# A change to a kernel

A Trainium2 kernel in raw Bass. Each change is traced through the code before it is run; then its result is given, and at the end why.

## The inputs

From the reference program:

~~~python
D_MODEL = 1024
BATCH = 1
SEQ = 256
DEPTH = 2
N_MIXERS = 2
MLA_HEADS = 8
MLA_Q_RANK = 384
MLA_KV_RANK = 256
MLA_NOPE_DIM = 128
MLA_ROPE_DIM = 64
MLA_V_DIM = 128
ROPE_THETA = 10000.0
MOBA_HEADS = 8
MOBA_HEAD_DIM = D_MODEL // MOBA_HEADS
MOBA_BLOCK = 256
MOBA_TOP_K = 3
REL_BUCKETS = 32
REL_MAX_DISTANCE = 1024
D_FF = 4 * D_MODEL
Q_BLOCK = 128
RMS_EPS = 1e-6
N_MLA_LAYERS = (DEPTH + 1) // 2
N_MOBA_LAYERS = DEPTH // 2
DEPTH_2 = 1
GRID_W = 64
CTX_LEN = 256
EPS = 1e-6
NA_HEADS = 8
HEAD_DIM = 64
NA_WIDTH = NA_HEADS * HEAD_DIM
NA_ROWS = 8
NA_COLS = 16
SSD_HEADS = 8
SSD_HEAD_DIM = 64
SSD_WIDTH = SSD_HEADS * SSD_HEAD_DIM
SSD_GROUPS = 2
SSD_STATE = 128
SSD_CONV = 3
SSD_CHUNK = 128
GN = SSD_GROUPS * SSD_STATE
XBC_WIDTH = SSD_WIDTH + 2 * GN
MIX_WIDTH = NA_WIDTH + SSD_WIDTH
IN_WIDTH = 3 * NA_WIDTH + SSD_WIDTH + XBC_WIDTH + 2 * SSD_HEADS
D_FF_2 = 2816
FFN_CONV = 3
_drawn_inputs = setup_inputs
def setup_inputs(seed=0):
    out = dict(first_inputs(seed))
    for name, value in second_inputs(seed + 1).items():
        if name != "x":
            out[name + "_2"] = value
    return out
def setup_inputs(seed=0):
    import zlib
    import numpy as np
    out = dict(_drawn_inputs(seed))
    spreads = {}
    factors = {'mla_q_a_norm': 5.154,
     'mla_kv_a_norm': 3.461,
     'mla_q_nope_norm': 5.835,
     'mla_q_rope_norm': 8.0,
     'mla_k_nope_norm': 7.248,
     'mla_k_rope_norm': 8.0,
     'moba_q_norm': 8.0,
     'moba_k_norm': 8.0,
     'ctx_2': 5.284,
     'ada_b_2': 4.563,
     'norm1_w_2': 3.671,
     'rpb_2': 8.0,
     'ssd_conv_b_2': 57.518,
     'a_log_2': 3.469,
     'ssd_d_2': 64.0,
     'ssd_norm_w_2': 5.502,
     'norm2_w_2': 3.37,
     'ffn_conv_b_2': 35.345}
    for name, (base, spread) in spreads.items():
        noise = np.random.default_rng([zlib.crc32(name.encode()), seed]).standard_normal(out[name].shape)
        drawn = base * np.exp(spread * noise) if base else spread * noise
        out[name] = __import__('jax').numpy.asarray(drawn.astype(out[name].dtype))
    for name, factor in factors.items():
        out[name] = (out[name] * factor).astype(out[name].dtype)
    return out
~~~

## The kernel

This version passes the check below. Parts that the changes do not touch are left out, as marked.

~~~python
import math
from contextlib import ExitStack
import numpy as np
import concourse.bass as bass
from concourse import mybir
F32 = mybir.dt.float32
F32R = mybir.dt.float32r
I32 = mybir.dt.int32
ALU = mybir.AluOpType
ACT = mybir.ActivationFunctionType
AX = mybir.AxisListType
P = 128
T = 256
D = 1024
KD = D // P
EPS = 1e-6
H = 8
QR, KVR, NOPE, ROPE, VD = 384, 256, 128, 64, 128
FF = 4096
BUCKETS = 32
# ... lines 21 to 24 left out
NEG = -1e30
SLOT = 2048
# ... lines 27 to 35 stand in the diff
        out[name] = at
        at += n
    out[None] = at
    return out
CA, RA, KA = starts(COLS), starts(ROWS), starts(CONSTS)
# ... lines 41 to 44 left out
def alternate(steps):
    seq = [(0, 0), (0, 1), (1, 0)]
    for s in range(1, steps):
# ... lines 48 to 54 stand in the diff
def plan():
    small, at = {}, 0
    for name, n in SMALL:
        small[name] = at
# ... lines 59 to 89 left out
MLPS = {"mlp0": "d0", "mlp1": "d1"}
GC, GU, RELEASED, SU = plan()
# ... lines 92 to 104 left out
def window_order():
# ... lines 106 to 114 left out
    for kind, i in seq:
        if kind != "O":
            units[(kind, i)] = n
            n += 1
    return seq, units
def spread(ap, at, n):
# ... lines 121 to 128 stand in the diff
        def sem(name):
            return stack.enter_context(nc.semaphore(name))
        raw = sbuf("raw", [P, 2, SLOT])
        split = sbuf("split", [P, 2, 2, SLOT], F32R)
        acts = sbuf("acts", [P, 2, 2, 2048], F32R)
        x = sbuf("x", [P, 2, D])
        work = sbuf("work", [P, 6144])
        bias = sbuf("bias", [P, 4096])
        gates = sbuf("gates", [P, 2, D])
        arena = sbuf("arena", [P, 14336])
        cols = sbuf("cols", [P, CA[None]])
        rows = sbuf("rows", [P, RA[None]])
        consts = sbuf("consts", [P, KA[None]])
# ... lines 142 to 148 stand in the diff
        sc = sbuf("sc", [P, 2, 8])
        ps = [stack.enter_context(nc.psum_tensor(f"bank{i}", [P, 512], F32)) for i in range(8)]
        def col(name, a=0, n=None):
            n = COLS[name] - a if n is None else n
            return cols[:, CA[name] + a:CA[name] + a + n]
        def row(name, a=0, n=None):
            n = ROWS[name] - a if n is None else n
            return rows[:, RA[name] + a:RA[name] + a + n]
        def const(name, a=0, n=None):
            n = CONSTS[name] - a if n is None else n
            return consts[:, KA[name] + a:KA[name] + a + n]
# ... lines 160 to 169 left out
        ident = const("ident")
        q0 = view(arena, 0, 2, H * 192)
        kv = view(arena, 3072, 2, H * 256)
        qnT = view(arena, 7168, H, T)
        knT = view(arena, 9216, H, T)
        qpT = view(arena, 11264, 4, T)
# ... lines 176 to 182 stand in the diff
        relu_t = view(arena, 0, 2, 512)
        square_t = view(arena, 1024, 2, 512)
        ctx = view(work, 0, 2, D)
        nqk = view(arena, 0, 2, 2 * NA)
# ... lines 187 to 201 left out
        select = arena[0:16, 0:2048]
# ... lines 203 to 206 left out
        gact = view(arena, 1024, 2, T)
        prod_t = view(arena, 2048, 2, T)
# ... lines 209 to 220 stand in the diff
        def act_pair(which, k, a, n):
            return tuple(acts[:, which, p, k * T + a:k * T + a + n] for p in range(2))
        x_in_sb = sem("x_loaded")
        ctx_in_sb = sem("ctx_loaded")
        params_in, consts_in_sb = sem("params_loaded"), sem("consts_loaded")
        select_in_sb = sem("select_loaded")
        rpb_loaded = sem("rpb_loaded")
        w_loaded = [sem(f"w_loaded{i}") for i in range(2)]
        hi_ready, lo_ready = sem("w_hi_ready"), sem("w_lo_ready")
        gemm_ready, down_used = sem("gemm_ready"), sem("chunk_used")
        out_hi, hidden_hi, glu_taps = sem("head_out_hi_ready"), sem("hidden_hi_ready"), sem("glu_outer_taps")
        down_loaded = [sem(f"glu_down_loaded{i}") for i in range(2)]
# ... lines 233 to 239 stand in the diff
        dve_step, pool_step = sem("dve_step"), sem("pool_step")
        normed = sem("rows_normed")
        x_normed = [sem(f"x_normed{t}") for t in range(2)]
        x_added, x_sq = sem("gated_product_added"), sem("x_squares_summed")
        latents_normed, heads_normed = sem("latents_normed"), sem("heads_normed")
        sq_ready, sq_used = sem("squares_ready"), sem("squares_used")
        angles, rotations = sem("angles_ready"), sem("rotations_ready")
        max_ready, exp_done, probs_ready = sem("max_ready"), sem("exp_done"), sem("probs_ready")
        silu_c, squared = sem("silu_c"), sem("relu_squared")
        ada_in = [sem(f"ada_in{i}") for i in range(2)]
        ada_used, ctx_terms = sem("ada_used"), sem("ctx_terms")
        means_ready, roots_ready = sem("means_ready"), sem("roots_ready")
        conv_mid, conv_act = sem("conv_centre"), sem("conv_activated")
        sp_abs, sp_exp, sp_u, sp_ln = (sem("softplus_" + n) for n in ("abs", "exp", "one_plus", "ln"))
        a_exp, dA_ready, ecum_ready = sem("a_exp"), sem("dA_ready"), sem("exp_cum")
        xw_ready, seg_exp = sem("xw_ready"), sem("seg_exp")
        w_mat, y_used, nqk_ready = sem("mask_matrix_ready"), sem("mask_matrix_used"), sem("nqk_rotated")
        glu_mid, glu_act = sem("glu_centre"), sem("glu_activated")
        out_ready, stored = sem("out_ready"), sem("stored")
        def gbank(u):
            return ps[u % 4]
        def sbank(u):
            return ps[4 + u % 4]
        def gemm_out(eng, u, i=None):
            eng.wait_ge(gemm_ready, u + 1 if i is None else 4 * i + (u + 1))
        def gemm_gone(eng, u):
            eng.wait_ge(gemm_free[u % 4], u // 4 + 1)
        def small_out(eng, u):
            eng.wait_ge(small_ready, u + 1)
        def small_gone(eng, u):
            eng.wait_ge(small_free[u % 4], u // 4 + 1)
# ... lines 271 to 273 left out
            def step(self, ins):
                ins.then_inc(self.sem, 1)
                self.n += 1
            def settle(self):
                self.eng.wait_ge(self.sem, self.n + self.turn)
# ... lines 279 to 285 left out
        def released(eng, c, i=None, per=0):
            kind, value = RELEASED[c]
# ... lines 288 to 301 left out
        def _(sp):
            sp.dma_start(x[:, :, :], x_in).then_inc(x_in_sb, 16)
            def load(name, j, i=None, pitch=0):
                c = GC[name] + j
                w, at = weights[name], j
# ... lines 307 to 348 left out
            def load_down(step, i=None):
                if i is not None or step >= 2:
                    sp.wait_ge(down_lo, step - 1 if i is None else 4 * i + (step - 1))
# ... lines 352 to 374 left out
        def _(pool):
            pool.memset(half[:, :], -0.5).then_inc(pool_step, 1)
            pool.wait_ge(pool_step, 1)
            def roots(first, last):
                for n in range(first, last):
# ... lines 380 to 402 stand in the diff
            roots(7, 9)
            for n in range(8):
# ... lines 405 to 407 left out
                pool.dma_start(bias[:, 2048 * u:2048 * u + 2048], weights["ada"][n + 2]).then_inc(ada_in[u], 16)
                acc, t = part[:, 12 + n // 2, :], [ctx_term(n, kk) for kk in range(4)]
                sums = [(t[0], t[0], t[1]), (t[2], t[2], t[3])] + ([(t[0], t[0], t[2]), (acc, acc, t[0])] if n % 2
                                                                   else [(acc, t[0], t[2])])
                for m, (dst, a, b) in enumerate(sums):
                    if m > 1:
                        pool.wait_ge(pool_step, CTX0 + 7 * (n // 2) + 3 * (n % 2) + m)
                    pool.tensor_tensor(dst, a, b, ALU.add).then_inc(pool_step, 1)
# ... lines 416 to 422 left out
        def _(pe):
            def small_start(u):
                if u >= 4:
                    pe.wait_ge(small_free[u % 4], u // 4)
            def gemm_start(u, i=None):
                if u >= 4:
                    pe.wait_ge(gemm_free[u % 4], u // 4 if i is None else i + u // 4)
            def weights_in(c, i=None, pitch=0):
                pe.wait_ge(lo_ready, c + 1 if i is None else pitch * i + (c + 1))
# ... lines 432 to 452 left out
            def rows_units(c, u, kts, width, piece, lhs, group=1, i=None, pitch=0):
                pieces = range(0, width, piece)
                for g in range(group):
                    weights_in(c + g, i, pitch)
                    w = slot(c + g, kts, width)
                    for m, a in enumerate(pieces):
                        for t in range(len(lhs)):
                            n = u + len(lhs) * m + t
                            if g == 0:
                                gemm_start(n, i)
                            for k in range(kts):
                                ins = product(gbank(n)[:, 0:piece], lhs[t](kts * g + k),
                                              tuple(p[:, k, a:a + piece] for p in w),
                                              g == 0 and k == 0, g == group - 1 and k == kts - 1)
                            if g == group - 1:
                                ins.then_inc(gemm_ready, 1)
                    if g < group - 1:
                        ins.then_inc(down_used, 1)
            def rows_gemm(name, chunks, kts, width, piece, lhs, group=1):
                per = len(lhs) * (width // piece)
                for j in range(0, chunks, group):
                    rows_units(GC[name] + j, GU[name] + per * (j // group), kts, width, piece, lhs, group)
            def rows_of(which, kts=0):
                return [lambda k, t=t: act_pair(which, kts + k, t * P, P) for t in range(2)]
# ... lines 477 to 484 left out
            def mlp(name, steps, tiles, turns, after=None):
                c0, u0, d0 = GC[name], GU[name], SU[MLPS[name]]
                seq = alternate(steps)
                def up(n, s, i=None):
                    weights_in(c0 + n, i, 8)
                    cols_unit(c0 + n, u0 + s, (0, 1), (0, 0), i)
                def down(n, s, i=None):
                    weights_in(c0 + n, i, 8)
                    pe.wait_ge(act_lo, LO0[name] + s + 1 if i is None else 4 * i + (LO0[name] + s + 1))
                    w = slot(c0 + n, tiles, D)
                    for half_ in range(2):
                        for t in range(2):
                            for k in range(tiles):
                                kt = (s % 2) * 2 + k
                                ins = product(sbank(d0 + 2 * half_ + t)[:, :], act_pair(1, kt, t * P, P),
                                              tuple(p[:, k, 512 * half_:512 * half_ + 512] for p in w),
                                              i is None and s == 0 and k == 0,
                                              i is None and s == steps - 1 and k == tiles - 1)
                            if i is None and s == steps - 1:
                                ins.then_inc(small_ready, 1)
                    if i is not None or s < steps - 1:
                        ins.then_inc(down_used, 1)
                for n in range(3):
                    if n == 2:
                        for u in range(d0, d0 + 4):
                            small_start(u)
                    (down if seq[n][0] else up)(n, seq[n][1])
                with pe.Fori(0, turns) as i:
                    for n in range(3, 11):
                        (down if seq[n][0] else up)(n, seq[n][1], i)
                for n in range(3 + 8 * turns, len(seq)):
# ... lines 516 to 521 stand in the diff
                    if kind == "S":
                        small_start(u)
                        scores(u, h)
                    elif kind == "P":
# ... lines 526 to 528 left out
                    else:
                        small_gone(pe, SU[name] + unit_c[("P", h)])
                        small_start(u)
                        pt = att[:, 2048 + 1024 * (h % 2):2048 + 1024 * (h % 2) + 384]
# ... lines 533 to 542 stand in the diff
                                    for a, f in enumerate(fs) for t in range(2)])
            for n in range(3):
                small_gone(pe, SU["cT"] + n)
            rows_gemm("mla_uq", 4, 3, 384, 384, rows_of(1))
# ... lines 547 to 561 left out
            def scores0(u, h):
# ... lines 563 to 567 left out
                pe.matmul(b[:, T:384], qpT[a:a + 64, h // 2, 0:P], kpT[a:a + 64, 0:P], start=False, stop=True)\
                    .then_inc(small_ready, 1)
# ... lines 570 to 794 left out
            d0 = SU["d2"]
# ... lines 796 to 798 left out
            def down(s, i=None):
                pe.wait_ge(act_lo, LO0["glu"] + s + 1 if i is None else 4 * i + (LO0["glu"] + s + 1))
                pe.wait_ge(down_lo, s + 1 if i is None else 4 * i + (s + 1))
                at = 2 * (s % 2)
                for half_ in range(2):
                    for t in range(2):
# ... lines 805 to 807 left out
                        if i is None and s == KF2 - 1:
                            ins.then_inc(small_ready, 1)
# ... lines 810 to 816 left out
            with pe.Fori(0, 5) as i:
                for s in range(1, 5):
                    up(s + 1, i)
                    down(s, i)
# ... lines 821 to 829 stand in the diff
                    return act.activation(out_, in_, ACT.Copy)
                return act.activation(out_, in_, ACT.Copy, scale=scale)
            def split_hi(c, i=None, pitch=0):
                loads = 16 * (c // 2 + 1)
                act.wait_ge(w_loaded[c % 2], loads if i is None else 8 * pitch * i + loads)
                n = chunk_width(c)
                copy(split[:, c % 2, 0, 0:n], raw[:, c % 2, 0:n]).then_inc(hi_ready, 1)
# ... lines 837 to 841 left out
            def empty(u, dst, n=512, scale=None, a=0):
                gemm_out(act, u)
                src = gbank(u)[:, a:a + n]
                copy(dst, src, scale).then_inc(gemm_free[u % 4], 1)
            def small_empty(u, dst, n=512, scale=None):
                small_out(act, u)
                copy(dst, sbank(u)[:, 0:n], scale).then_inc(small_free[u % 4], 1)
# ... lines 849 to 852 left out
            def pair_empty(u, dst, scale=None):
                small_out(act, u)
                copy(dst, halves(u), scale).then_inc(small_free[u % 4], 1)
# ... lines 856 to 871 left out
            def norm_second_tile(root):
                act.wait_ge(roots_ready, root)
                copy(xn[:, 1, :], x[:, 1, :], stat[:, 1:2]).then_inc(x_normed[1], 1)
# ... lines 875 to 880 left out
            def mlp(name, steps, turns, hidden, beside=None, peel=0):
                c0, seq = GC[name], alternate(steps)
                def chunk(n, i=None):
                    used(c0 + n, i, 8)
                    if not seq[n][0]:
                        hidden(seq[n][1], i)
                    if beside:
                        beside(n, i)
                for n in range(3 + 8 * peel):
                    chunk(n)
                with act.Fori(peel, turns) as i:
                    for n in range(3, 11):
# ... lines 893 to 912 stand in the diff
                    k = 2 * n + f
                    ins = copy(acts[:, 1, 0, k * T:(k + 1) * T], sbank(SU["cT"] + n)[:, f * T:(f + 1) * T],
                               col("c_norm", k, 1))
                ins.then_inc(act_hi, 1)
            used(GC["mla_in"] + 3)
            n = 0
            for name, dst, each, per in (("mla_uq", q0, 192, 2), ("mla_ukv", kv, 256, 4)):
                for m in range(8):
                    u, t, p = GU[name] + m, m % 2, m // 2
                    if m % per == 0 and (name, m) != ("mla_ukv", 4):
# ... lines 923 to 928 left out
                    sq = att[:, 512 * (n % 2):512 * (n % 2) + 2 * w].rearrange("p (a b) -> p a b", a=2)
                    act.activation(sq, src, ACT.Square).then_inc(sq_ready, 1)
                    copy(dst[:, t, 2 * each * p:2 * each * (p + 1)], gbank(u)[:, 0:2 * each])\
                        .then_inc(gemm_free[u % 4], 1)
                    n += 1
            small_empty(SU["kpe"], kpT, T)
            for n in range(4):
                pair_empty(SU["qn"] + n, pair(qnT, n), col("q_nope"))
            for n in range(4):
                pair_empty(SU["kn"] + n, pair(knT, n), col("k_nope"))
            for n in range(2):
                pair_empty(SU["qp"] + n, pair(qpT, n))
            used(GC["mla_ukv"] + 1)
            def causal_attention(name, count):
                def probabilities(h):
                    b = h % 2
                    act.wait_ge(max_ready, count + h + 1)
                    for tile, a, n in ((1, 0, 256), (0, 256, 128)):
                        ins = act.activation(att[:, 1024 + 512 * b + a:1024 + 512 * b + a + n],
                                             att[:, 512 * b + a:512 * b + a + n], ACT.Exp,
                                             bias=stat[:, 56 + 2 * b + tile:57 + 2 * b + tile],
# ... lines 950 to 954 left out
                def head_out(h):
                    u = SU[name] + unit_c[("O", h)]
                    small_out(act, u)
                    copy(acts[:, 1, 0, h * T:(h + 1) * T], sbank(u)[:, 0:T]).then_inc(out_hi, 1)
                for h in range(H + 2):
                    if h < H:
                        probabilities(h)
                    if h >= 2:
# ... lines 963 to 983 stand in the diff
                    act.activation(relu_t[:, s % 2, :], gbank(u)[:, :], ACT.Relu).then_inc(gemm_free[u % 4], 1)
                    act.wait_ge(gemm_free[u % 4], u // 4 + 1 if i is None else i + (u // 4 + 1))
                    hi = acts[:, 1, 0, 512 * (s % 2):512 * (s % 2) + 512]
                    if name == "mlp0":
                        act.activation(hi, relu_t[:, s % 2, :], ACT.Square).then_inc(hidden_hi, 1)
                        return
                    act.activation(square_t[:, s % 2, :], relu_t[:, s % 2, :], ACT.Square).then_inc(squared, 1)
                    act.wait_ge(squared, s + 1 if i is None else 4 * i + (s + 1))
                    copy(hi, square_t[:, s % 2, :]).then_inc(hidden_hi, 1)
                mlp(name, 16, 3, hidden, beside, peel)
            project_to_x("mla_o")
# ... lines 995 to 1007 stand in the diff
                    used(c0 + j, i, 4)
# ... lines 1009 to 1058 left out
            for j in range(4):
# ... lines 1060 to 1062 left out
                for n in (2 * j, 2 * j + 1):
                    u, y, m = conv_units[n]
                    gemm_out(act, u)
                    act.activation(y, gbank(u)[:, 0:m], ACT.Identity, scale=col("conv_w", 3 * n + 1, 1),
                                   bias=col("conv_b", n, 1)).then_inc(conv_mid, 1)
# ... lines 1068 to 1103 left out
            for i in range(2 * H + 1):
                if i < 2 * H:
                    u = SU["na"] + unit_w[("S", i)]
                    act.wait_ge(max_ready, 2 * H + i + 1)
                    act.activation(att[:, 1024 + 512 * (i % 2):1536 + 512 * (i % 2)], sbank(u)[:, :], ACT.Exp,
                                   bias=stat[:, 56 + i % 2:57 + i % 2], accum_out=stat[:, 60 + i % 2:61 + i % 2])\
# ... lines 1110 to 1158 left out
        def _(v):
            st = Steps(v, dve_step)
            step, settle = st.step, st.settle
            roots = []
# ... lines 1163 to 1228 left out
            def scaled_lo(name, n, k0, tiles, gain, hi):
                u = SU[name] + n
                v.wait_ge(act_hi, hi)
                for a in range(tiles):
                    at = (k0 + a) * T
# ... lines 1234 to 1239 left out
            def add_units(units, ns, small=False, gate=None):
# ... lines 1241 to 1253 left out
                if gate is not None:
                    for n in ns:
                        half, t = n // 2, n % 2
                        dst = x[:, t, 512 * half:512 * (half + 1)]
                        v.tensor_tensor(dst, dst, att[:, 512 * n:512 * (n + 1)], ALU.add).then_inc(x_added, 1)
# ... lines 1259 to 1265 left out
            def mlp(name, steps, turns, per, hidden, beside=None, peel=0, after=None):
                c0, seq = GC[name], alternate(steps)
                def chunk(n, i=None):
                    used(c0 + n, i, 8)
                    if not seq[n][0]:
                        hidden(seq[n][1], i)
                    if beside:
                        beside(n, i)
                for n in range(3 + 8 * peel):
                    chunk(n)
                with v.Fori(peel, turns) as i:
                    st.enter(i, per, peel)
                    for n in range(3, 11):
                        chunk(n, i)
                st.leave(turns - peel)
                for n in range(3 + 8 * turns, len(seq) - 1):
# ... lines 1282 to 1295 stand in the diff
                step(v.tensor_scalar(ang[:, 32 * t:32 * t + 32], const("inv_freq"), posf[:, t:t + 1], None, ALU.mult))
            settle()
            step(v.tensor_scalar(turns, ang, 1.0 / (2 * math.pi), MAGIC, ALU.mult, ALU.add))
# ... lines 1299 to 1308 left out
            step(v.tensor_scalar(sines, ang, pi32, -pi32, ALU.min, ALU.max))
            settle()
            step(v.scalar_tensor_tensor(cosines, sines, -1.0, sines, ALU.mult, ALU.min))
# ... lines 1312 to 1317 stand in the diff
            for s_, (a, n) in enumerate(widths):
                for t in range(2):
# ... lines 1320 to 1332 left out
                step(v.scalar_tensor_tensor(kp[t], kp[t], stat[:, 6 + t:7 + t], row("k_rope"), ALU.mult, ALU.mult))
# ... lines 1334 to 1349 left out
            for n in range(16):
# ... lines 1351 to 1365 left out
                at = (8 if n < 8 else 40) + 8 * t + 2 * p
# ... lines 1367 to 1376 left out
            qp = qh[:, :, NOPE:192]
            step(v.tensor_tensor(qp, qp, spread(stat[:, 24:40], 1, ROPE), ALU.mult))
            settle()
            step(v.tensor_tensor(qp, qp, spread(row("q_rope"), 0, 16), ALU.mult))
# ... lines 1381 to 1397 left out
            def causal_attention(name, scale, bias_of, count):
# ... lines 1399 to 1418 left out
                def head_lo(h):
                    u = SU[name] + unit_c[("O", h)]
                    v.wait_ge(out_hi, count + h + 1)
                    v.tensor_tensor(acts[:, 1, 1, h * T:(h + 1) * T], sbank(u)[:, 0:T],
                                    acts[:, 1, 0, h * T:(h + 1) * T].bitcast(F32), ALU.subtract)\
                        .then_inc(small_free[u % 4], 1)
# ... lines 1425 to 1436 left out
            def square_relu(name):
                def hidden(s, i=None):
                    u, b = GU[name] + s, s % 2
                    if name == "mlp0":
                        v.wait_ge(gemm_free[u % 4], u // 4 + 1 if i is None else i + (u // 4 + 1))
                        step(v.tensor_tensor(square_t[:, b, :], relu_t[:, b, :], relu_t[:, b, :], ALU.mult))
                        settle()
                    v.wait_ge(hidden_hi, HID0[name] + s + 1 if i is None else 4 * i + (HID0[name] + s + 1))
                    v.tensor_tensor(acts[:, 1, 1, 512 * b:512 * b + 512], square_t[:, b, :],
# ... lines 1446 to 1481 stand in the diff
                    for m in range(j - 1, j + 1) if j % 2 else ():
                        v.wait_ge(sq_ready, 4 * i + (17 + m))
                        sq = att[:, 512 * (m % 2):512 * (m % 2) + 512].rearrange("p (a b) -> p a b", a=4)
                        v.tensor_reduce(stat[:, bass.ds(8 * i + (8 + 16 * (m % 2) + 4 * (m // 2)), 4)], sq, AX.X,
                                        ALU.add).then_inc(sq_used, 1)
# ... lines 1487 to 1491 left out
            for t in range(2):
                used(GC["qkv"] + 9 + t)
                qk = qkv[:, t, 0:2 * D].rearrange("p (h d) -> p h d", d=P)
                ins = v.tensor_tensor(qk, qk, spread(stat[:, 8 + 16 * t:24 + 16 * t], 1, P), ALU.mult)
                if t:
                    ins.then_inc(heads_normed, 1)
# ... lines 1498 to 1504 stand in the diff
            cols_out("m1", col("mlp_norm", 8, 8))
            used(GC["moba_o"] + 3)
# ... lines 1507 to 1509 left out
            def ada_half(n, i=None):
# ... lines 1511 to 1513 left out
                chunk, half_ = (n - 3) // 2, (n - 3) % 2
                v.wait_ge(ada_in[half_], 64 * k + 16 * (chunk + 1))
# ... lines 1516 to 1613 left out
            grid = const("grid")
# ... lines 1615 to 1664 left out
            for g in range(2):
# ... lines 1666 to 1668 left out
                upto, since = const("upto", 0, P), const("since", P, P)
# ... lines 1670 to 1746 left out
                step(v.tensor_tensor(heads(yrow[:, t, :]), heads(xsr[:, t, :]), spread(row("ssd_d"), 1, 64), ALU.mult))
# ... lines 1748 to 1820 left out
def t5_thresholds():
    n = np.arange(1, 4096)
    exact = BUCKETS // 2
    large = exact + (np.log(n.astype(np.float32) / np.float32(exact)) / np.float32(math.log(1024 / exact))
                     * np.float32(BUCKETS - exact)).astype(np.int32)
    bucket = np.where(n < exact, n, np.minimum(large, BUCKETS - 1))
    return np.array([0] + [n[bucket >= b][0] for b in range(1, BUCKETS)], np.float32)
def constants():
    i = np.arange(P)
    upto = (i[:, None] <= i[None, :]).astype(np.float32)
    one = np.ones((P, P), np.float32)
    c = np.zeros((P, KA[None]), np.float32)
    def put(name, a):
        c[:, KA[name]:KA[name] + CONSTS[name]] = a
# ... lines 1835 to 1842 left out
    tok = np.arange(T)
    freqs = np.float32(10000.0) ** (-np.arange(16, dtype=np.float32) / np.float32(16))
    ang = np.concatenate([(tok // 64).astype(np.float32)[:, None] * freqs, (tok % 64).astype(np.float32)[:, None] * freqs], 1)
# ... lines 1846 to 1852 stand in the diff
def kernel(**inputs):
    import concourse.bacc as bacc
# ... lines 1855 to 1864 left out
    def mlp(layer):
        parts = (chunks(g["mlp_w_in"][layer], KD, 256), chunks(g["mlp_w_out"][layer], 2, D))
        return np.stack([parts[down][step] for down, step in alternate(FF // 256)])
    ada = g["ada_w_2"][0].reshape(2, 4, P, 12, 512).transpose(3, 0, 2, 1, 4).reshape(24, P, 2048)
    weights = {
# ... lines 1870 to 1881 left out
    col = {
# ... lines 1883 to 1890 left out
        "fconv_w": g["ffn_conv_w_2"][0].reshape(3, KF2, P).transpose(2, 1, 0).reshape(P, 3 * KF2),
        "fconv_b": tiles(g["ffn_conv_b_2"]), "ssd_norm": tiles(g["ssd_norm_w_2"]),
# ... lines 1893 to 1899 stand in the diff
    wide = np.full((H, 15, 64 + 127), NEG, np.float32)
    wide[:, :, 48:79] = rpb
    col_start = np.clip(np.arange(64) - 8, 0, 48)
# ... lines 1903 to 1905 left out
        per_w[w, :, :, a:a + 16] = wide[:, :, 63 - w + a:63 - w + a + 16]
    rpb_l = np.empty((2, 64, 2, H, 4, 64), np.float32)
# ... lines 1908 to 1920 stand in the diff
    nc = bacc.Bacc("TRN2", target_bir_lowering=False, num_devices=1)
    arrays = {}
    def dram(name, a):
        arrays[name] = a
# ... lines 1925 to 1934 stand in the diff
~~~

## The check

Each version is built for the chip and then run in the instruction-level simulator with its race detector on. The run must end, and the outputs must be finite and agree with the reference within bounds. A version can fail by a data race, a semaphore race, a deadlock, NaN or inf, wrong values, a read of memory that it has not written, or a refusal by the build. The simulator fills memory that was never written with NaN and refuses most reads of bytes that still belong to an earlier tile.

## Change 1, to the kernel above

~~~diff
--- before.py
+++ after.py
@@ -27,9 +27,10 @@
 MAGIC = 12582912.0
 COLS = dict(attn_norm=16, mlp_norm=16, c_norm=5, q_nope=1, k_nope=1, moba_q=1, moba_k=1, norm1=8, norm2=8,
             ada_cols=32, conv_w=24, conv_b=8, fconv_w=3 * KF2, fconv_b=KF2, ssd_norm=4, c=8, c_ctx=8)
-ROWS = dict(q_rope=ROPE, k_rope=ROPE, table=BUCKETS * H, dt_bias=16, a_log=16, ssd_d=8)
-CONSTS = dict(ident=128, upto=256, since=256, after=128, before=128, ones=128, causal=384, grid=128, inv_freq=32,
-              thresholds=32)
+ROWS = dict(q_rope=ROPE, k_rope=ROPE, dt_bias=16, a_log=16, ssd_d=8)
+CONSTS = dict(ident=128, upto=256, since=256, after=128, before=128, ones=128, causal=384, grid=128, inv_freq=32)
+T5ROWS = 8
+T5N = T5ROWS * 384
 def starts(sizes):
     at, out = 0, {}
     for name, n in sizes.items():
@@ -48,7 +49,7 @@
         seq += [(0, s + 1)] if s + 1 < steps else []
         seq.append((1, s))
     return seq
-SMALL = [("h0", 4), ("cT", 3), ("kpe", 1), ("qn", 4), ("kn", 4), ("qp", 2), ("att0", 24), ("m0", 4), ("d0", 4),
+SMALL = [("t5a", 6), ("h0", 4), ("t5b", 18), ("cT", 3), ("kpe", 1), ("qn", 4), ("kn", 4), ("qp", 2), ("att0", 24), ("m0", 4), ("d0", 4),
          ("h1", 4), ("q1", 4), ("k1", 4), ("att1", 24), ("m1", 4), ("d1", 4), ("hx", 4), ("dtrow", 1),
          ("cum", 1), ("cumcol", 1), ("later", 1), ("xsrow", 5), ("state", 2), ("cb", 2),
          ("nq", 2), ("nk", 2), ("na", 32), ("seg", 8), ("yoff", 4), ("yT", 2), ("m2", 4), ("d2", 4)]
@@ -121,8 +122,8 @@
     dims = [list(x) for x in ap.ap]
     dims.insert(1 + at, [0, n])
     return bass.AP(ap.tensor, ap.offset, dims)
-def program(nc, weights, x_in, ctx_in, cols_in, rows_in, consts_in, select_in, pos_col_in, pos_row_in, rpb_in, gates_dram,
-            final_dram, out):
+def program(nc, weights, x_in, ctx_in, cols_in, rows_in, consts_in, select_in, pos_col_in, t5_pos_in, t5_cols_in, rpb_in, gates_dram,
+            final_dram, t5_dram, out):
     with ExitStack() as stack:
         def sbuf(name, shape, dt=F32):
             return stack.enter_context(nc.sbuf_tensor(name, shape, dt))
@@ -142,7 +143,9 @@
         stat = sbuf("stat", [P, 384])
         half = sbuf("half", [P, 48])
         posc = sbuf("posc", [P, 2], I32)
-        posr = sbuf("posr", [P, T], I32)
+        post = sbuf("post", [P, 448], I32)
+        t5c = sbuf("t5c", [P, 66])
+        t5w = sbuf("t5w", [P, 2, 32], F32R)
         posf = sbuf("posf", [P, 2])
         rot = sbuf("rot", [P, 2, 2, 32])
         adac = sbuf("adac", [P, 80])
@@ -176,7 +179,7 @@
         kpT = view(arena, 12288, T)
         kpe2 = view(arena, 12544, 2, 128)
         proj = view(arena, 7168, 2, 704)
-        dist, deltas = bias[:, 3072:3456], bias[:, 3840:4096]
+        posb, t5d = bias[:, 3072:3520], bias[:, 3776:3808]
         qkv = view(arena, 0, 2, 3 * D)
         q1T = view(arena, 6144, H, T)
         k1T = view(arena, 8192, H, T)
@@ -209,12 +212,12 @@
         final = arena[:, 8192:8192 + D]
         raw_down = view(arena, 4096, 2, D)
         split_down = acts[:, 1, :, 1024:2048]
-        def above(b):
-            return bias[:, 3456:3840] if b % 2 else arena[:, 12032:12416]
-        def t5_term(b, h):
-            at = 8192 + 384 * (5 * (b % 2) + h - 3)
-            return arena[:, at:at + 384]
-        CTX0 = 5 * (BUCKETS - 1) + 1
+        def t5_ind(b):
+            return acts[:, 1, :, :].rearrange("p a b -> p (a b)")[:, 0:T5N]
+        def t5_rows(b):
+            at = 8576 if b % 2 else 0
+            return arena[0:32, at:at + T5N]
+        CTX0 = 1
         def ctx_term(n, kk):
             at = (12288 if n % 2 else 2048) + 512 * kk
             return arena[:, at:at + 512]
@@ -233,7 +236,9 @@
         down_hi, down_lo, glu_used = sem("glu_down_hi"), sem("glu_down_lo"), sem("glu_down_used")
         act_hi, act_lo = sem("activation_hi_ready"), sem("activation_lo_ready")
         final_in, gates_in = sem("final_loaded"), sem("gates_loaded")
-        t5_start, t5_above, t5_terms = sem("t5_started"), sem("t5_above"), sem("t5_terms")
+        t5_pos_sb, t5_inds, t5_evicted = sem("t5_params_loaded"), sem("t5_indicators"), sem("t5_evicted")
+        t5_stored = [sem(f"t5_rows_stored{i}") for i in range(2)]
+        t5_bias_in = sem("t5_bias_loaded")
         gemm_free = [sem(f"gemm_free{i}") for i in range(4)]
         small_ready = sem("small_ready")
         small_free = [sem(f"small_free{i}") for i in range(4)]
@@ -380,23 +385,7 @@
                     a, b = ROOTS[n]
                     pool.wait_ge(means_ready, n + 1)
                     pool.tensor_tensor(stat[:, a:b], stat[:, a:b], half[:, 0:b - a], ALU.pow).then_inc(roots_ready, 1)
-            roots(0, 5)
-            pool.wait_ge(t5_start, 1)
-            def add_terms(b, i=None):
-                pool.wait_ge(t5_terms, b if i is None else 2 * i + b)
-                for h in range(3, H):
-                    acc = bias[:, 384 * h:384 * (h + 1)]
-                    pool.tensor_tensor(acc, acc, t5_term(b, h), ALU.add).then_inc(pool_step, 1)
-            with pool.Fori(0, (BUCKETS - 4) // 2) as i:
-                add_terms(1, i)
-                pool.wait_ge(pool_step, 10 * i + 6)
-                add_terms(2, i)
-                pool.wait_ge(pool_step, 10 * i + 11)
-            roots(5, 6)
-            for b in range(BUCKETS - 3, BUCKETS):
-                add_terms(b)
-                pool.wait_ge(pool_step, 5 * b + 1)
-            roots(6, 7)
+            roots(0, 7)
             pool.wait_ge(small_ready, SU["att1"] + 24)
             for j in range(2):
                 pool.dma_start(bias[:, 2048 * j:2048 * j + 2048], weights["ada"][j]).then_inc(ada_in[j], 16)
@@ -516,6 +505,14 @@
                     (down if seq[n][0] else up)(n, seq[n][1])
                     if after:
                         after(n)
+            def t5_products(b):
+                pe.wait_ge(t5_inds, b + 1)
+                for n in range(6):
+                    u = SU["t5b"] + 6 * (b - 1) + n if b else SU["t5a"] + n
+                    ind = t5_ind(b)[:, 512 * n:512 * (n + 1)]
+                    small_start(u)
+                    pe.matmul(sbank(u)[0:32, :], t5w[:, 0, :], ind, start=True, stop=False)
+                    pe.matmul(sbank(u)[0:32, :], t5w[:, 1, :], ind, start=False, stop=True).then_inc(small_ready, 1)
             def causal_attention(name, scores, value, count):
                 for kind, h in seq_c:
                     u = SU[name] + unit_c[(kind, h)]
@@ -533,10 +530,14 @@
                         pe.matmul(sbank(u)[:, 0:T], value(0, h), pt[:, 0:T], start=True, stop=False)
                         pe.matmul(sbank(u)[:, P:T], value(1, h), pt[:, T:384], start=False, stop=True)\
                             .then_inc(small_ready, 1)
+            t5_products(0)
             pe.wait_ge(consts_in_sb, 16)
             rows_to_cols("h0")
             pe.wait_ge(act_lo, LO["h0"])
-            rows_gemm("mla_in", 4, 4, 352, 352, rows_of(0), 2)
+            for j in range(2):
+                rows_units(GC["mla_in"] + 2 * j, GU["mla_in"] + 2 * j, 4, 352, 352, rows_of(0), 2)
+                t5_products(1 + j)
+            t5_products(3)
             pe.wait_ge(latents_normed, 1)
             for n, fs in enumerate(((0, 1), (2, 3), (4,))):
                 flip(SU["cT"] + n, [(T * a + P * t, proj[:, t, f * P:(f + 1) * P])
@@ -821,9 +822,11 @@
             down(KF2 - 1)
         @block.scalar
         def _(act):
+            act.dma_start(post[:, :], t5_pos_in).then_inc(t5_pos_sb, 16)
+            act.dma_start(t5c[:, :], t5_cols_in).then_inc(t5_pos_sb, 16)
             act.dma_start(consts[:, :], consts_in).then_inc(consts_in_sb, 16)
             for dst, src in ((cols[:, :], cols_in), (rows[:, :], rows_in),
-                             (posc[:, :], pos_col_in), (posr[:, :], pos_row_in)):
+                             (posc[:, :], pos_col_in)):
                 act.dma_start(dst, src).then_inc(params_in, 16)
             def copy(out_, in_, scale=None):
                 if scale is None:
@@ -893,20 +896,40 @@
                         chunk(n, i)
                 for n in range(3 + 8 * turns, len(seq) - 1):
                     chunk(n)
+            def t5_evict(b):
+                for n in range(6):
+                    u = SU["t5b"] + 6 * (b - 1) + n if b else SU["t5a"] + n
+                    small_out(act, u)
+                    if b >= 2 and n == 0:
+                        act.wait_ge(t5_stored[b % 2], 16 * (b // 2))
+                    act.activation(t5_rows(b)[:, 512 * n:512 * (n + 1)], sbank(u)[0:32, :], ACT.Identity,
+                                   bias=t5c[0:32, 65:66]).then_inc(small_free[u % 4], 1)
+            def t5_store(b):
+                for n in range(6):
+                    small_gone(act, SU["t5b"] + 6 * (b - 1) + n if b else SU["t5a"] + n)
+                act.dma_start(t5_dram[:, T5N * b:T5N * (b + 1)], t5_rows(b)).then_inc(t5_stored[b % 2], 16)
+            act.wait_ge(t5_pos_sb, 32)
+            t5_evict(0)
             split_hi(0)
             split_hi(1)
+            t5_store(0)
             cols_hi("h0")
-            act.wait_ge(params_in, 64)
+            act.wait_ge(params_in, 48)
             act.activation(sc[:, :, :], col("c", 0, 16).rearrange("p (a b) -> p a b", a=2), ACT.Silu)\
                 .then_inc(silu_c, 1)
             act.wait_ge(angles, 1)
-            act.activation(rot[:, :, :, :].rearrange("p a b c -> p (a b c)"), bias[:, 128:256], ACT.Sin)\
+            act.activation(rot[:, :, :, :].rearrange("p a b c -> p (a b c)"), bias[:, 3648:3776], ACT.Sin)\
                 .then_inc(rotations, 1)
             for n in range(4):
                 if n < 3:
                     used(GC["mla_in"] + n)
                 for t in range(2 * (n % 2)):
                     empty(GU["mla_in"] + n - 1 + t, proj[:, t, 352 * (n // 2):352 * (n // 2) + 352], 352)
+                if n % 2:
+                    t5_evict(1 + n // 2)
+                    t5_store(1 + n // 2)
+            t5_evict(3)
+            t5_store(3)
             for n, fs in enumerate((2, 2, 1)):
                 small_out(act, SU["cT"] + n)
                 for f in range(fs):
@@ -963,21 +986,16 @@
                         head_out(h - 2)
                     if 1 <= h <= H:
                         transposed(h - 1)
+            for n in range(2):
+                act.wait_ge(t5_stored[n], 32)
+            for g in range(4):
+                act.dma_start(bias[32 * g:32 * g + 32, 0:3072].rearrange("p (h c) -> p h c", h=H),
+                              t5_dram[8 * g:8 * g + 8, :].rearrange("h (r c) -> r h c", c=384))\
+                    .then_inc(t5_bias_in, 16)
             causal_attention("att0", 0)
             def all_used(name, n):
                 for j in range(n):
                     used(GC[name] + j)
-            def t5_terms_of(n, i=None):
-                b = n - 1
-                if b < 1:
-                    return
-                k = 0 if i is None else i
-                act.wait_ge(t5_above, 8 * k + b)
-                if b >= 2:
-                    act.wait_ge(pool_step, 40 * k + (5 * (b - 2) + 1))
-                for h in range(3, H):
-                    ins = copy(t5_term(b, h), above(b), deltas[:, bass.ds(8 * H * k + (H * b + h), 1)])
-                ins.then_inc(t5_terms, 1)
             def square_relu(name, beside=None, peel=0):
                 def hidden(s, i=None):
                     u = GU[name] + s
@@ -995,13 +1013,11 @@
             norm_second_tile(5)
             cols_hi("m0")
             used(GC["mla_o"] + 3)
-            square_relu("mlp0", t5_terms_of)
+            square_relu("mlp0")
             x_squares(SU["d0"], range(4), True)
             norm_second_tile(6)
             cols_hi("h1")
             used(GC["mlp0"] + 31)
-            t5_terms_of(BUCKETS - 1)
-            t5_terms_of(BUCKETS)
             c0, u0 = GC["qkv"], GU["qkv"]
             with act.Fori(0, 2) as i:
                 for j in range(4):
@@ -1282,14 +1298,36 @@
                     chunk(n)
                     if after:
                         after(n)
+            def t5_indicator(b):
+                if b:
+                    v.wait_ge(small_ready, SU["t5b"] + 6 * (b - 1) if b > 1 else SU["t5a"] + 6)
+                ind = t5_ind(b).rearrange("p (r c) -> p r c", c=384)
+                for half_, a, n in ((1, 0, 256), (0, 256, 128)):
+                    q = posb[:, 384 + 32 * half_ + T5ROWS * b:384 + 32 * half_ + T5ROWS * (b + 1)]
+                    ins = v.scalar_tensor_tensor(ind[:, :, a:a + n], spread(q, 1, n), t5c[:, 64:65],
+                                                 spread(posb[:, a:a + n], 0, T5ROWS), ALU.subtract, ALU.is_ge)
+                    if half_:
+                        step(ins)
+                    else:
+                        ins.then_inc(t5_inds, 1)
+            v.wait_ge(t5_pos_sb, 32)
+            step(v.tensor_copy(posb, post[:, :]))
+            step(v.tensor_tensor(t5d, t5c[:, 0:32], t5c[:, 32:64], ALU.subtract))
+            settle()
+            step(v.tensor_copy(t5w[:, 0, :], t5d))
+            settle()
+            step(v.tensor_tensor(t5w[:, 1, :], t5d, t5w[:, 0, :].bitcast(F32), ALU.subtract))
+            settle()
+            t5_indicator(0)
             v.wait_ge(x_in_sb, 16)
             norm_rows(x, xn, xn)
-            v.wait_ge(params_in, 64)
+            v.wait_ge(params_in, 48)
             v.wait_ge(consts_in_sb, 16)
             split_lo(0)
             cols_out("h0", col("attn_norm", 0, 8))
             split_lo(1)
-            ang, turns, cosines, sines = (bias[:, a:a + 64] for a in (0, 64, 128, 192))
+            t5_indicator(1)
+            ang, turns, cosines, sines = (bias[:, a:a + 64] for a in (3520, 3584, 3648, 3712))
             step(v.tensor_copy(posf[:, :], posc[:, :]))
             settle()
             for t in range(2):
@@ -1312,6 +1350,8 @@
             settle()
             v.tensor_scalar(cosines, cosines, math.pi / 2, None, ALU.add).then_inc(angles, 1)
             all_used("mla_in", 3)
+            t5_indicator(2)
+            t5_indicator(3)
             for u in range(4):
                 gemm_gone(v, GU["mla_in"] + u)
             widths = ((0, QR), (QR, KVR), (QR + KVR, ROPE))
@@ -1446,36 +1486,11 @@
                                     acts[:, 1, 0, 512 * b:512 * b + 512].bitcast(F32), ALU.subtract)\
                         .then_inc(act_lo, 1)
                 return hidden
-            table = row("table")
-            step(v.tensor_scalar(dist[:, 0:256], posr[:, :], -1.0, posf[:, 1:2], ALU.mult, ALU.add))
-            step(v.tensor_scalar(dist[:, 256:384], posr[:, 0:P], -1.0, posf[:, 0:1], ALU.mult, ALU.add))
-            step(v.tensor_tensor(deltas[:, H:], table[:, H:], table[:, 0:-H], ALU.subtract))
-            for h in range(H):
-                ins = v.tensor_scalar(bias[:, 384 * h:384 * h + 384], const("causal"), table[:, h:h + 1], None, ALU.add)
-                if h < H - 1:
-                    step(ins)
-            ins.then_inc(t5_start, 1)
-            v.wait_ge(t5_start, 1)
-            def bucket_step(b, i=None):
-                if b == 0:
-                    return
-                k = 0 if i is None else i
-                settle()
-                if b > 2:
-                    v.wait_ge(t5_terms, 8 * k + (b - 2))
-                v.tensor_scalar(above(b), dist, const("thresholds")[:, bass.ds(8 * k + b, 1)], None, ALU.is_ge)\
-                    .then_inc(t5_above, 1)
-                v.wait_ge(t5_above, 8 * k + b)
-                for h in range(3):
-                    acc = bias[:, 384 * h:384 * h + 384]
-                    step(v.scalar_tensor_tensor(acc, above(b), deltas[:, bass.ds(8 * H * k + (H * b + h), 1)], acc,
-                                                ALU.mult, ALU.add))
-            mlp("mlp0", 16, 3, 28, square_relu("mlp0"), bucket_step)
+            mlp("mlp0", 16, 3, 4, square_relu("mlp0"))
             add_units(SU["d0"], range(4), small=True)
             norm_x(2)
             cols_out("h1", col("attn_norm", 8, 8))
             used(GC["mlp0"] + 31)
-            bucket_step(BUCKETS - 1)
             with v.Fori(0, 2) as i:
                 for j in range(4):
                     used(GC["qkv"] + j, i, 4)
@@ -1498,7 +1513,7 @@
                 else:
                     step(ins)
             used(GC["qkv"] + 11)
-            v.wait_ge(pool_step, 5 * (BUCKETS - 1) + 1)
+            v.wait_ge(t5_bias_in, 64)
             causal_attention("att1", 1.0 / math.sqrt(P), lambda h: bias[:, 384 * h:384 * h + 384], H)
             project_to_x("moba_o")
             norm_x(3)
@@ -1846,7 +1861,6 @@
     grid = np.stack([np.cos(ang), np.sin(ang)], 1)
     put("grid", grid.reshape(2, P, 64).transpose(1, 0, 2).reshape(P, 128))
     put("inv_freq", np.float32(10000.0) ** (-np.arange(0, 64, 2, dtype=np.float32) / np.float32(64)))
-    put("thresholds", t5_thresholds())
     select = np.zeros((16, 16, P), np.float32)
     select[np.arange(16), np.arange(16)] = 1.0
     return c, select.reshape(16, 16 * P)
@@ -1893,7 +1907,7 @@
         "c": tiles(g["c_2"]), "c_ctx": tiles(g["c_ctx_2"]),
     }
     row = {
-        "q_rope": g["mla_q_rope_norm"], "k_rope": g["mla_k_rope_norm"], "table": g["rel_bias_table"],
+        "q_rope": g["mla_q_rope_norm"], "k_rope": g["mla_k_rope_norm"],
         "dt_bias": g["dt_bias_2"], "a_log": g["a_log_2"], "ssd_d": g["ssd_d_2"],
     }
     rpb = g["rpb_2"][0]
@@ -1908,13 +1922,29 @@
     for r in range(4):
         rpb_l[r % 2, :, r // 2] = per_w[:, :, 7 - r:11 - r, :]
     consts, select = constants()
+    table, pos = g["rel_bias_table"], g["positions"].reshape(T)
+    t5_cols = np.zeros((4, BUCKETS, 66), np.float32)
+    t5_pos = np.empty((4, BUCKETS, 448), np.int32)
+    t5_pos[:, :, :384] = np.concatenate([pos, pos[:P]])
+    t5_pos[:, BUCKETS - 1, :384] = -np.concatenate([np.arange(T), np.arange(P)])
+    t5_cols[:, :, 64] = np.append(t5_thresholds()[1:], 1.0)
+    for q in range(4):
+        t5_cols[q, :BUCKETS - 1, 8 * q:8 * q + 8] = table[1:]
+        t5_cols[q, :BUCKETS - 1, 32 + 8 * q:40 + 8 * q] = table[:-1]
+        t5_cols[q, BUCKETS - 1, 8 * q:8 * q + 8] = NEG
+        for m in range(2):
+            at = P * m + 32 * q
+            t5_pos[q, :, 384 + 32 * m:416 + 32 * m] = pos[at:at + 32]
+            t5_pos[q, BUCKETS - 1, 384 + 32 * m:416 + 32 * m] = -np.arange(at, at + 32)
+    t5_cols[0, :, 65] = np.tile(table[0], 4)
     rows_tiled = lambda a: np.ascontiguousarray(a.reshape(2, P, D).transpose(1, 0, 2))
     data = {
         "x": rows_tiled(g["x"][0]), "ctx": rows_tiled(g["ctx_2"][0]),
         "cols": np.ascontiguousarray(np.concatenate([col[k] for k in COLS], 1)),
         "rows": np.concatenate([row[k].reshape(-1) for k in ROWS])[None],
         "consts": consts, "select": select,
-        "pos_col": np.ascontiguousarray(g["positions"].reshape(2, P).T), "pos_row": g["positions"].reshape(1, T),
+        "pos_col": np.ascontiguousarray(g["positions"].reshape(2, P).T), "t5_pos": t5_pos.reshape(P, 448),
+        "t5_cols": t5_cols.reshape(P, 66),
         "rpb": np.ascontiguousarray(rpb_l.reshape(P, 4096)),
         "gates": np.ascontiguousarray(ada_b[[2, 5]].reshape(1, 2 * D)), "final": g["final_norm_w_2"].reshape(1, D),
     }
@@ -1925,10 +1955,11 @@
         return nc.dram_tensor(name, a.shape, mybir.dt.from_np(a.dtype), kind="ExternalInput").ap()
     w_aps = {k: dram("w_" + k, a) for k, a in weights.items()}
     d = {k: dram("in_" + k, a) for k, a in data.items()}
-    for k in ("rows", "pos_row", "gates", "final"):
+    for k in ("rows", "gates", "final"):
         d[k] = bass.AP(d[k].tensor, 0, [[0, P], [1, data[k].shape[1]]])
     out = nc.dram_tensor("out", (P, 2, D), F32, kind="ExternalOutput").ap()
-    program(nc, w_aps, d["x"], d["ctx"], d["cols"], d["rows"], d["consts"], d["select"], d["pos_col"], d["pos_row"],
-            d["rpb"], d["gates"], d["final"], out)
+    t5_dram = nc.dram_tensor("t5_rows", (32, 4 * T5N), F32, kind="Internal").ap()
+    program(nc, w_aps, d["x"], d["ctx"], d["cols"], d["rows"], d["consts"], d["select"], d["pos_col"],
+            d["t5_pos"], d["t5_cols"], d["rpb"], d["gates"], d["final"], t5_dram, out)
     got = run(nc, [arrays], core_ids=[0]).results[0]["out"]
     return np.ascontiguousarray(got.reshape(P, 2, D).transpose(1, 0, 2).reshape(1, T, D))
~~~

### Trace

1. The hunks in order.
 - Constants: `table` leaves ROWS and `thresholds` leaves CONSTS; `T5N` = 8·384 = 3072.
 - `SMALL`: `t5a` (6 units) goes before `h0`, `t5b` (18) after it.
 - Buffers: `posr` goes; `post` [128,448] I32, `t5c` [128,66] and `t5w` [128,2,32] F32R come; `posb`, `t5d` sit in `bias`; `t5_ind` is in `acts[:,1]`; `t5_rows` is in `arena[0:32]`.
 - Semaphores: `t5_pos_sb`, `t5_inds`, `t5_evicted`, two `t5_stored`, `t5_bias_in`.
 - Pool: the bucket additions go; `CTX0` becomes 1.
 - PE: `t5_products(0..3)` around `h0` and `mla_in`.
 - ACT: parameter DMAs, `t5_evict`, `t5_store`, four loads into `bias`; the term copies go.
 - DVE: `t5_indicator(0..3)` replaces `bucket_step`; angles move to columns 3520 to 3776; `per` goes from 28 to 4.
 - Host: `t5_pos`, `t5_cols`, and the DRAM tensor `t5_rows` of [32, 12288].

2. Unit numbers. `t5a` is 0..5, `h0` 6..9, `t5b` 10..27, `cT` starts at 28. Does PE issue in that order? It runs `t5_products(0)`, `rows_to_cols("h0")`, then gemm pair 0, products 1 (10..15), gemm pair 1, products 2 (16..21), products 3 (22..27). It does. Later units shift by 24, a multiple of 4, so their banks are unchanged. `rows_units(GC+2*j, GU+2*j)` repeats what `rows_gemm` did with group 2: `per` is 2 and j//group is 0, 1.

3. Indicator reuse. `t5_indicator(b)` waits on `small_ready` at 6 for b=1, 10+6=16 for b=2, 22 for b=3. Those are the counts at which products 0, 1, 2 have ended, so PE has finished reading `t5_ind`. The later ACT writes of `acts[:,1,0,...]` for `cT` follow `t5_evict(3)`, whose `small_out` reaches 28. Closed.

4. Could the new interleaving deadlock? Units 4 and 5 need the frees of 0 and 1 from ACT's `t5_evict(0)`, which precedes ACT's weight splits and needs only indicator 0, DVE's first work after the parameters. Unit 10 needs unit 6 freed by DVE's `cols_out("h0", ...)`. DVE issues indicator 1 before the angles; ACT waits for the angles, then `used` twice and two `empty` calls, then `t5_evict(1)`, which lets unit 14 start. PE goes on to gemm pair 1, which releases DVE's `all_used("mla_in", 3)`. Indicator 2 at 16 then follows, products 2, evict 2; indicator 3 at 22, products 3, evict 3. No cycle appears in the printed lines.

5. Arithmetic and layout. `scalar_tensor_tensor` gives (q − threshold) ≥ k, that is, distance ≥ threshold. Row 31 holds negated indices and threshold 1: −i−1 ≥ −j marks j > i, the masked keys, with weight `NEG`. The two F32R products use the high part and its remainder. Output partition 8q+h, column 3072b+384r+c stands for query 32q+8b+r. The load for g takes rows 8g..8g+7, splits 12288 as 32×384 and writes partitions 32g..32g+31. The host's `t5_cols[q, :, 8q:8q+8]` agrees. Column 65 gives partitions 0..31 `table[0]` four times. The values agree with the removed code.

6. Operands. Each matmul writes 32 partitions by 512 fp32, one bank. ACT reads PSUM and writes SBUF; the DMA source is SBUF, as the Trainium skill's PSUM page requires, since DMA cannot reach PSUM. `t5w` and `t5d` are written before `t5_inds` rises. SBUF grows by 1792+264+256−1024−1024−128 = 136 bytes per partition; small.

7. Counts of removed blocks. `mlp0`'s loop now has one `step` in each of 4 hidden stages, so `per`=4; the earlier 28 was 4 plus 8·3. Pool has one `pool_step` increment left before the context terms, the memset, so `CTX0`=1. `params_in` has three DMAs, 48. `t5_pos_sb` has two DMAs with one wait at the full 32; `t5_bias_in` four with 64. Closed.

8. `bias` regions. `posb` is 3072..3520, angles 3520..3776, `t5d` 3776..3808. The loads write 0..3072, so they touch none of these. ACT waits on both `t5_stored` at 32 before those loads, so the DRAM write comes before the DRAM read. Closed.

9. Reuse of `t5_rows`. Slot 0 is `arena[0:32, 0:3072]`, slot 1 is `arena[0:32, 8576:11648]`. `t5_evict(2)` waits `t5_stored[0]` ≥ 16 and `t5_evict(3)` waits `t5_stored[1]` ≥ 16, so stores 0 and 1 have finished reading before the slots are rewritten. Each store waits on `small_gone` for its six units, so the activations have landed. Within the new code the buffers are guarded. Slot 1 begins where `proj` ends: 7168+2·704 = 8576. Closed on that side. The place of `xn` is left out.

10. Who next writes slots 0 and 1 after stores 2 and 3? `q0 = view(arena, 0, 2, H * 192)` covers columns 0..3072, exactly slot 0. `knT = view(arena, 9216, H, T)` covers 9216..11264 and `qpT` begins at 11264, both inside slot 1's range. ACT issues `t5_store(2)` at n=3, then `t5_evict(3)`, `t5_store(3)`, the `cT` copies, and then `copy(dst[:, t, 2 * each * p:2 * each * (p + 1)], gbank(u)...)` with `dst` = `q0`. Its first write takes `arena[:, 0:384]`, including partitions 0..31, which store 2 reads.

11. Does anything order store 2's read before that write? Store 2 raises `t5_stored[0]` from 16 to 32. Every wait on it: `t5_evict` at 16·(b//2), which for b=2 and b=3 is 16; and the pair `act.wait_ge(t5_stored[n], 32)`, placed just before `causal_attention("att0", 0)`, after all of `q0`, `kv`, `qnT`, `knT`, `qpT`. Is the issue order on ACT enough? No: the Trainium skill's DMA page has transfers run on SDMA engines and gives the completion semaphore as the ordering a kernel has. PE and DVE never wait on `t5_stored`, so `gemm_out` and the latent waits carry no such knowledge to ACT. The lines left out in this loop are unchanged and cannot name the new semaphore. Timing may usually finish the store first, as six activations and several gemms intervene, but nothing guarantees it.

12. The same holds for store 3: it raises `t5_stored[1]` to 32, and `pair_empty(SU["kn"] + n, pair(knT, n), ...)` on ACT writes `knT`, all partitions, before the 32 wait. This is a second pair of the same kind.

13. Weighing. Layout, counts and deadlock checks closed. The fault met first is the unordered pair store 2 reading `arena[0:32, 0:3072]` against ACT writing `q0`; the second is store 3 against `knT` and `qpT`. Both lack an ordering on every schedule, though the values would probably come out right. The forecast is that the race detector reports a data race on `arena`; the remaining doubt is a detector that only notices accesses overlapping in time.

Verdict before the run: it fails with a data race (chance of passing: 20 in 100).

### Result

The version failed with a data race.

~~~text
RaceCondition: Single-core race (core 0)
WRITE(arena) without proper synchronization with prior op READ(arena) that updates t5_rows_stored0 to 32, but this WRITE only waited on t5_rows_stored0 >= 16. The prior op is SDMA packets on HWDGE queue of Activation (qActDynamicHW) engines 0,1,2,3,4,5,6,7,8,9,10,11,12,13,14,15 (#8 on engine 0).
Prior Instruction I-4966 : ACT DMACopy wait:S[small_free1]>=6 out=[dt.float32@t5_rows_set+6144:[[12288, 32], [1, 3072]]] in=[dt.float32@arena_set:[[14336, 32], [1, 3072]]] queue=qActDynamicHW mode=Copy oob_is_err=True cce_op=AluOpType.bypass single_packet=False ant_dge_precooked=True  update:S[t5_rows_stored0]+=16
Current Instruction I-5003 : ACT Activation out=[dt.float32@arena_set:[[14336, 128], [1, 384]]] in=[dt.float32@bank0_set:[[512, 128], [1, 384]], 0, 1, 0] func=ActivationFunctionType.Copy  update:S[gemm_free0]++1
~~~

## Trying a fix

Steps 10 and 11 found it: I-4966 is store 2, I-5003 the first `q0` copy, ordered only to 16 of 32. Slot 1 needs the same cure, first for `qnT`, columns 7168 to 9216. Moving both waits ahead of `q0` covers both and still precedes the bias loads.

~~~diff
--- before.py
+++ after.py
@@ -939,4 +939,6 @@
                 ins.then_inc(act_hi, 1)
             used(GC["mla_in"] + 3)
+            for n in range(2):
+                act.wait_ge(t5_stored[n], 32)
             n = 0
             for name, dst, each, per in (("mla_uq", q0, 192, 2), ("mla_ukv", kv, 256, 4)):
@@ -987,6 +989,4 @@
                     if 1 <= h <= H:
                         transposed(h - 1)
-            for n in range(2):
-                act.wait_ge(t5_stored[n], 32)
             for g in range(4):
                 act.dma_start(bias[32 * g:32 * g + 32, 0:3072].rearrange("p (h c) -> p h c", h=H),
~~~

ACT now holds full counts of stores 2 and 3 before writing `q0`, `qnT`, `knT` or `qpT`, and its later bias loads inherit them. Both stores are already issued and need nothing that follows, so no cycle arises; no count or space changes. The remaining risk is a fault hidden until now, likely in the mlp0 loop, where removed bucket waits may have ordered something in left-out lines. Chance of passing: 82 in 100.

The patched version passed the check.

The pass confirms that the two waits close the reported race in the simulator; the patched version was not run on a chip. It cures the fault at its source. It gives up the overlap of store 3 with the `q0` and `kv` copies, which do not touch slot 1: by the printed lines, `t5_stored[1]` could be awaited after that loop, before the `qnT` copies. The two waits were not tested apart.

## Why change 1 failed

The deciding rule, from the Trainium skill's DMA page: only the full completion count shows that a transfer has finished, so a wait for the previous store's count proves nothing about the next one. Before the change, no bias rows were staged in `arena` for a DMA to read, so the `q0` copies had no such reader to wait for.

A chip is exposed too: a late store could carry `q0` values into the bias rows. How often is not run.

The trace in hindsight. Step 11 decided it. False or incomplete details:
- Step 5, "stands for query 32q+8b+r": that is the row within a tile; for c below 256 the query is 128+32q+8b+r.
- Step 7, "with one wait at the full 32": `t5_pos_sb` has two, one on ACT and one on DVE.
- Step 10, "both inside slot 1's range": slot 1 is 8576..11648 and `qpT` is 11264..12288, so only 11264..11648 overlaps.
- Step 11, "for b=2 and b=3 is 16", given as waits on `t5_stored[0]`: b=3 waits on `t5_stored[1]`.
- Step 13, "store 3 against `knT` and `qpT`": `qnT` also overlaps, at 8576..9216, and is written before both.

No run reported the second fault; the patched version guards it. The pass settles the deadlock and value doubts in the simulator. Step 11 also reasoned about left-out lines.

To carry over. When a change stages data in a reused buffer and stores it by DMA from ACT or SP, find the next writer of every column of that buffer and, where it is a compute instruction, check that its write is ordered after the full semaphore count of the last store that reads that column, by its own wait or through another engine that waited, and not only after the count of the store before.
